# A change to a kernel

A Trainium2 kernel in raw Bass. Each change is traced through the code before it is run; then its result is given, and at the end why.

## The inputs

From the reference program:

~~~python
D_MODEL = 1024
BATCH = 1
SEQ = 512
DEPTH = 1
CHUNK = 64
Q_BLOCK = 128
NORM_EPS = 1e-6
MASK_VALUE = -1e30
TINY = 1e-30
MIX_WIDTH = D_MODEL
HGRN_HEADS = 4
HGRN_WIDTH = MIX_WIDTH // 4
HGRN_KEY_DIM = HGRN_WIDTH // HGRN_HEADS
HGRN_VAL_DIM = HGRN_WIDTH // HGRN_HEADS
POOL_WINDOWS = (2, 4, 8, 16)
POOL_GROUPS = len(POOL_WINDOWS)
POOL_WIDTH = MIX_WIDTH // 4
POOL_GROUP_DIM = POOL_WIDTH // POOL_GROUPS
FOX_HEADS = 8
FOX_WIDTH = MIX_WIDTH // 2
FOX_HEAD_DIM = FOX_WIDTH // FOX_HEADS
IN_WIDTHS = (HGRN_WIDTH, HGRN_WIDTH, HGRN_WIDTH, HGRN_WIDTH,
             POOL_WIDTH, POOL_WIDTH,
             FOX_WIDTH, FOX_WIDTH, FOX_WIDTH, FOX_WIDTH, FOX_HEADS)
IN_WIDTH = int(sum(IN_WIDTHS))
IN_SPLIT_POINTS = tuple(int(v) for v in np.cumsum(IN_WIDTHS)[:-1])
RWKV_HEAD = 64
RWKV_HEADS = D_MODEL // RWKV_HEAD
RWKV_DIM = RWKV_HEADS * RWKV_HEAD
DECAY_LORA = 64
ICLR_LORA = 64
GATE_LORA = 160
GN_EPS = 64e-5
RWKV_COLS = sum(RWKV_SPLIT)
NSA_HEAD = 64
CONV_W = 3
def setup_inputs(seed=0):
    out = dict(first_inputs(seed))
    for name, value in second_inputs(seed + 1).items():
        if name != "x":
            out[name + "_2"] = value
    return out
def setup_inputs(seed=0):
    import zlib
    import numpy as np
    out = dict(_drawn_inputs(seed))
    spreads = {}
    factors = {'rwkv_a0_2': 2.791, 'rwkv_ln_b_2': 4.801, 'cmp_pos_k_2': 8.0, 'ffn_conv_b_2': 4.124}
    for name, (base, spread) in spreads.items():
        noise = np.random.default_rng([zlib.crc32(name.encode()), seed]).standard_normal(out[name].shape)
        drawn = base * np.exp(spread * noise) if base else spread * noise
        out[name] = __import__('jax').numpy.asarray(drawn.astype(out[name].dtype))
    for name, factor in factors.items():
        out[name] = (out[name] * factor).astype(out[name].dtype)
    return out
~~~

## The kernel

This version passes the check below. Parts that the changes do not touch are left out, as marked.

~~~python
import concourse.bass as bass
from concourse import mybir
from contextlib import ExitStack
FP32 = mybir.dt.float32
FP32R = mybir.dt.float32r
ALU = mybir.AluOpType
ACT = mybir.ActivationFunctionType
AX = mybir.AxisListType
P = 128
T = 512
TT = T // P
D = 1024
# ... lines 13 to 56 left out
def build_program(nc, d, x_saved, fc_saved, out):
    with ExitStack() as ctx:
# ... lines 59 to 154 left out
        lo_wa, lo_g1, lo_g2 = view(at, T), view(at + 512, T), view(at + 1024, T)
        at += 1536
        lora_w, g2_a, g2_b = view(at, D), view(at + 1024, D), view(at + 2048, D)
# ... lines 158 to 178 left out
        both = (slice(0, DH), slice(DH, P))
# ... lines 180 to 198 left out
        g_q, t3_q = (b_h.rearrange("p n t -> p (n t)"), k_h.rearrange("p n t -> p (n t)"))
        g_q, t3_q = (x.rearrange("p (c x) -> p c x", c=TT) for x in (g_q, t3_q))
# ... lines 201 to 297 left out
            jobs(("p1", name), TT if name in ("i", "v") else 1)
            if name in LEVEL_AFTER:
                jobs(("hl", LEVEL_AFTER[name]), 4 if LEVELS[LEVEL_AFTER[name]] == 64 else 2)
            if name in STATE_AFTER:
                jobs(("hs", STATE_AFTER[name]), 1)
            if name == "i":
                jobs("hk", 2)
        first_of_all_banks = total[0]
        attention_jobs("fox", FOX_HEADS * TT // 4, True)
        jobs("y1", 8)
        jobs("n2", KT)
        jobs("lora", 3)
        J = {}
        def job(*key):
            J[key] = total[0]
            total[0] += 1
        def twice(q, *kinds):
            for kind in kinds:
                for n in range(2):
                    job(q, kind, n)
        for q in range(4):
            if q == 0:
                job(q, "k", 0)
            twice(q, "decay", "a")
            job(q, "k", 1)
            job(q, "r", 0)
            job(q, "ss")
            job(q, "r", 1)
            twice(q, "kk")
            job(q, "v", 0)
            if q:
                twice(q - 1, "out")
            job(q, "v", 1)
            twice(q, "tb", "tk", "low")
            for c in range(TT):
                for x in range(2):
                    job(q, "gram", c, x)
            twice(q, "tv")
            job(q, "bonus")
            for lev, kinds in enumerate((("pa", "pb"), ("pa", "pb", "pd"), ("pa", "pd"))):
                for g in range(2):
                    for kind in kinds:
                        job(q, kind, g, lev)
            for g in range(2):
                job(q, "pd", g, 3)
                job(q, "x0", g)
            for g in range(2):
                job(q, "mx", g)
                job(q, "mu", g, 0)
            twice(q, "ta")
            for g in range(2):
                job(q, "my", g, 0)
# ... lines 350 to 356 stand in the diff
                job(q, "w", c)
# ... lines 358 to 364 stand in the diff
            job(q, "st")
        jobs("kcvc", 4)
        twice(3, "out")
        for n in range(8):
            job("q", n)
            for key in ((), ("hidden", 0), ("hidden", 1), ("blocks", 0), ("blocks", 1), ("gates", 0), ("gates", 1), ())[n:n + 1]:
                if key:
                    job(*key)
        job("cs", 0)
        def block_jobs(i):
            for m in range(3):
                job("cv", i, m)
            if i < TT - 1:
                job("cs", i + 1)
        jobs("ks", 2)
        block_jobs(0)
        jobs("vs", 4)
        block_jobs(1)
        jobs("kw", 2)
        block_jobs(2)
        jobs("vw", 4)
        block_jobs(3)
        attention_jobs("nsa", NSA_HEADS * TT // 2)
        jobs("merge", 32)
        jobs("y2", 8)
        jobs("n3", KT)
        jobs("ff", 44)
        jobs("y3", 8)
        def ra(q, kind, n=0):
            return J[q, kind, n]
        full = [sem(f"bank_full{b}") for b in range(BANKS)]
        free = [sem(f"bank_free{b}") for b in range(BANKS)]
        def bank_use(j):
            if j < first_of_all_banks:
                return j % FEW_BANKS, j // FEW_BANKS
            b, n = (j - first_of_all_banks) % BANKS, (j - first_of_all_banks) // BANKS
            return b, n + ((first_of_all_banks - b + FEW_BANKS - 1) // FEW_BANKS if b < FEW_BANKS else 0)
        def ps(j):
            return bank[bank_use(j)[0]][:, :]
        def wait_full(eng, j):
            b, n = bank_use(j)
            eng.wait_ge(full[b], n + 1)
        def wait_read(eng, j):
            b, n = bank_use(j)
            eng.wait_ge(free[b], n + 1)
        def claim(pe, j):
            b, n = bank_use(j)
            if n:
                pe.wait_ge(free[b], n)
            elif b >= FEW_BANKS:
                pe.wait_ge(sem("hg_taken"), b - FEW_BANKS + 1)
        def cols(w, a, b):
# ... lines 417 to 423 left out
        def add_use(loads, k, width, cuts, releases):
# ... lines 425 to 428 left out
            for (ks, cs), (how, value) in zip(cuts, releases):
# ... lines 430 to 434 left out
                if how == "job":
                    piece_of[value] = p
                    use_of[value] = n
        def channels(job, *loads, apart=1):
            width = sum(src.shape[2] for _, src in loads)
            cuts = [(slice(0, KT), slice(a, min(a + P, width))) for a in range(0, width, P)]
            add_use(loads, KT, width, cuts, [("job", job + apart * n) for n in range(len(cuts))])
        def tokens(job, w, a, width, rows=D, by_tile=False):
# ... lines 443 to 445 left out
            while k < rows // P:
                nk = min(2 * per_piece, rows // P - k)
                src = w[k * P:(k + nk) * P, a:a + width].rearrange("(k p) c -> p k c", p=P)
                cuts = [(slice(x, x + per_piece), slice(0, width)) for x in range(0, nk, per_piece)]
                ends = []
                for n in range(len(cuts)):
                    if k + (n + 1) * per_piece + held >= rows // P:
                        ends.append(("job", job + TT - 1))
# ... lines 454 to 458 left out
            for i in range(TT - 1):
                piece_of[job + i] = piece_of[job + TT - 1]
# ... lines 461 to 513 left out
        def wait_released(eng, p):
            how, value = released[p]
            if how == "job":
# ... lines 517 to 538 left out
        L_RW = plan_loads("rwkv", [(lora_w, d["c_lora_w"]), (g2_a, d["rwkv_g2_2"][0:128, :]),
                                   (g2_b[96:128], d["rwkv_g2_2"][128:160, :]),
# ... lines 541 to 562 left out
        def fox_quad(k):
            i, units = tile_of(k), []
            for tile in (2 * (k // TT), 2 * (k // TT) + 1):
                for x in range(2):
                    half, h = slice(x * DH, x * DH + DH), 2 * tile + x
# ... lines 568 to 570 left out
        def nsa_quad(k):
            p, i, units = k // TT, tile_of(k), []
            for keys, v in ((k_s, v_s), (k_w, v_w)):
                for x in range(2):
                    half, g = slice(x * DH, x * DH + DH), 2 * (p // 4) + x
# ... lines 576 to 597 left out
        def _(sp):
# ... lines 599 to 631 left out
            for i in range(TT):
                for hf in range(2) if i == TT - 1 else (None,):
                    part = slice(0, D) if hf is None else slice(512 * hf, 512 * hf + 512)
# ... lines 635 to 638 left out
        def _(pe):
            def mm(o, w, x, first=True, last=True):
                return pe.matmul(o, w, x, start=first, stop=last)
            def fill(j, ins):
                ins.then_inc(full[bank_use(j)[0]], 1)
            def transposes(j, tiles, width=P):
                claim(pe, j)
                for i, t in enumerate(tiles):
                    ins = pe.transpose(ps(j)[:, i * P:(i + 1) * P], t, ident)
                fill(j, ins)
            def mm3(o, w, x, first, last):
                mm(o, w[0], x[0], first, False)
                mm(o, w[0], x[1], False, False)
                return mm(o, w[1], x[0], False, last)
# ... lines 653 to 658 left out
            def to_channels(j, x, turned=None):
                w = take_piece()
                claim(pe, j)
# ... lines 662 to 666 left out
                fill(j, ins)
            def to_tokens(j0, x, width, ready=None, by_tile=False):
                k0, kt = 0, x[0].shape[1]
                while k0 < kt:
# ... lines 671 to 678 left out
                    for i, m in order:
                        if k0 == 0:
                            claim(pe, j0 + i)
# ... lines 682 to 686 left out
                        if k0 + nk * (m + 1) == kt:
                            fill(j0 + i, ins)
# ... lines 689 to 691 left out
            def norm(n, xn):
                first = FEW_BANKS if n == 0 else KT
                for ks in (range(first), range(first, KT)):
                    for i in range(TT):
                        pe.wait_ge(sem("norm_scaled"), TT * n + i + 1)
                        for k in ks:
                            j = base["n%d" % (n + 1)] + k
                            if i == 0:
                                claim(pe, j)
                            ins = pe.transpose(ps(j)[:, i * P:(i + 1) * P], xn[:, i, k * P:(k + 1) * P], ident)
                            if i == TT - 1:
                                fill(j, ins)
            def attend(name, between=()):
                order = base[name]
                done, quads, quad, probs, pt = ATT[name]
                def scores(s, b):
# ... lines 708 to 710 left out
                    for x in range(2):
                        if b == 0 or not shared(s):
                            claim(pe, order["S", s, 2 * b + x])
                    for x in range(2):
                        q, keys, _ = quad(s)[2 * b + x]
                        j = order["S", s, 2 * b + x]
                        ins = mm(ps(j)[:, at_:at_ + w], q, keys, True, name == "nsa")
                        if last and name == "nsa":
                            fill(j, ins)
                    if name == "fox":
                        for x in range(2):
                            j = order["S", s, 2 * b + x]
                            ins = mm(ps(j)[:, at_ + w - P:at_ + w], ident_r, mask_r, False, True)
                            if last:
                                fill(j, ins)
# ... lines 726 to 730 left out
                for s in range(quads + 3):
# ... lines 732 to 737 left out
                    if s >= 3:
# ... lines 739 to 743 left out
                        claim(pe, j)
                        units = quad(k)
                        for b in range(2):
                            for n in range(tile_of(k) + 1):
                                for x in range(2):
                                    ins = mm(ps(j)[x * DH:x * DH + DH, b * P:(b + 1) * P], units[2 * b + x][2][n],
                                             pt[:, (4 * k + 2 * b + x) % 8, n * P:(n + 1) * P], n == 0, n == tile_of(k))
                        pe.wait_ge(sem("factors_ready"), done + k + 1)
                        for b in range(2):
                            for x in range(2):
                                ins = mm(ps(j)[x * DH:x * DH + DH, 256 + b * P:256 + (b + 1) * P],
                                         across(factors(k)[:, 2 * b + x:2 * b + x + 1]), ident)
                        fill(j, ins)
# ... lines 757 to 764 left out
            def level_products(i):
# ... lines 766 to 771 left out
                if LEVELS[i] != 64:
                    j = base["hl", i]
                    for x in range(2):
                        claim(pe, j + x)
                    for c in range(TT):
                        for n in range(2):
                            at_ = (2 * c + n) * DH
                            for x in range(2):
                                half = slice(x * DH, x * DH + DH)
                                for z in range(2):
                                    tok = slice(c * P + z * DH, c * P + z * DH + DH)
                                    ins = mm(ps(j + x)[z * DH:z * DH + DH, at_:at_ + DH], k[half, n, tok], q[half, n, tok])
                                if c == TT - 1 and n == 1:
                                    fill(j + x, ins)
                    return
                for pair in range(2):
                    j = base["hl", i] + 2 * pair
                    for x in range(2):
                        claim(pe, j + x)
                    for m in range(4):
                        c, n = 2 * pair + m // 2, m % 2
                        for x in range(2):
                            half = slice(x * DH, x * DH + DH)
                            tok = slice(c * P, (c + 1) * P)
                            ins = mm(ps(j + x)[:, m * P:(m + 1) * P], k[half, n, tok], q[half, n, tok])
                            if m == 3:
                                fill(j + x, ins)
            for name in P1:
# ... lines 800 to 810 left out
                if name in STATE_AFTER:
# ... lines 812 to 817 left out
                    claim(pe, j)
                    for n in range(2):
                        ch = slice(n * P, (n + 1) * P)
                        ins = mm(ps(j)[:, ch], hk_keys[:, n, c, :], hv_tok[:, c, ch])
                    fill(j, ins)
# ... lines 823 to 826 left out
            for n in range(2):
                for c in range(TT):
                    tok = slice(c * P, (c + 1) * P)
                    if c:
                        mm(bank[6 + n][:, tok], hg_state[:, c - 1, n, :], hg_q[:, n, tok], True, False)
                    for x in range(2):
                        ins = mm(bank[6 + n][x * DH:x * DH + DH, tok],
# ... lines 834 to 836 left out
            def by_head(j, src):
                claim(pe, j)
                for c in range(TT):
                    for n in range(2):
                        ins = mm(ps(j)[:, 4 * c + 2 * n:4 * c + 2 * n + 2], src[:, n, c * P:(c + 1) * P], head_sel)
                fill(j, ins)
            def spread(j, scale, n):
                claim(pe, j)
                for c in range(TT):
                    for x in range(2):
                        at_ = 4 * c + 2 * n + x
                        ins = mm(ps(j)[x * DH:x * DH + DH, c * P:(c + 1) * P], across(scale[:, at_:at_ + 1]), ident)
                fill(j, ins)
            def hg_squares():
# ... lines 851 to 853 left out
                for c in range(2):
                    j = fox["pool", c]
                    claim(pe, j)
                    fill(j, mm(ps(j), pool_w[:, c, :], pool_s[:, c, 16:528]))
            def hg_spread():
                pe.wait_ge(sem("hg_scale"), 1)
                for n in range(2):
                    spread(fox["spread", n], hg_stat, n)
            for name in P1:
                if name[0:2] in ("qc", "kc"):
                    wait_read(pe, base["p1", name])
            for i in range(TT):
                wait_read(pe, base["p1", "v"] + i)
            pe.wait_ge(sem("mask_ready"), 1)
            attend("fox", (hg_squares, hg_spread))
            project_out("y1", (mix_hi, mix_lo), "mix_lo")
            norm(1, norm_2)
            for n in range(3):
                to_channels(base["lora"] + n, h_both, None if n else "n2")
            to_channels(J[0, "k", 0], h_both)
            have(pe, "rwkv")
            pe.wait_ge(sem("lora_ready"), 1)
            heads = [(n, x, 2 * n + x, both[x]) for n in range(2) for x in range(2)]
            def plain(t):
                return lambda z, c, h: t[both[z], c, h, :]
            def b_gram(z, c, h):
                return gram_a(z)[both[z], c, h, :]
            def pair_of_tiles(j, g, w, x):
                left, right = (t if t is b_gram else plain(t) for t in (w, x))
                claim(pe, j)
                for c in (2 * g, 2 * g + 1):
                    for h in range(4):
                        at_ = (4 * (c % 2) + h) * DH
                        for z in range(2):
                            ins = mm(ps(j)[both[z], at_:at_ + DH], left(z, c, h), right(z, c, h))
                fill(j, ins)
            def values_of_keys(j, g):
                claim(pe, j)
                for c in (2 * g, 2 * g + 1):
                    for h in range(4):
                        at_ = (4 * (c % 2) + h) * DH
                        for z in range(2):
                            other = both[1 - z]
                            ins = mm(ps(j)[both[z], at_:at_ + DH], gram_a(z)[other, c, h, :], uv[other, z, c, h * DH:(h + 1) * DH])
                fill(j, ins)
            def turned(j, g, w):
                claim(pe, j)
                for c in (2 * g, 2 * g + 1):
                    for h in range(4):
                        at_ = (4 * (c % 2) + h) * DH
                        for z in both:
                            ins = mm(ps(j)[z, at_:at_ + DH], w[z, c, h, :], ident[z, z])
                fill(j, ins)
            def rwkv_out(q):
# ... lines 908 to 913 stand in the diff
                return ins
            for q in range(4):
                for kind, half in (("decay", slice(0, 64)), ("a", slice(64, 128))):
                    for n in range(2):
                        j = J[q, kind, n]
                        c0 = (2 * q + n) * P
                        claim(pe, j)
                        fill(j, mm(ps(j), lora_w[half, c0:c0 + P], lo_wa[half, :]))
                to_channels(J[q, "k", 1], h_both)
                to_channels(J[q, "r", 0], h_both)
                pe.wait_ge(sem("kk_squares"), 2 * (q + 1))
                by_head(J[q, "ss"], t1_q)
                to_channels(J[q, "r", 1], h_both)
                w_v = take_piece()
                claim(pe, J[q, "v", 0])
                some_channels(J[q, "v", 0], w_v, range(3))
                pe.wait_ge(sem("kk_scale"), q + 1)
                for n in range(2):
                    spread(J[q, "kk", n], kk_stat, n)
                fill(J[q, "v", 0], some_channels(J[q, "v", 0], w_v, range(3, KT)))
                if q:
                    rwkv_out(q - 1)
                to_channels(J[q, "v", 1], h_both)
                pe.wait_ge(sem("operands_ready"), 2 * q + 1)
                for kind, src in (("tb", b_h), ("tk", k_h)):
                    for n in range(2):
                        transposes(J[q, kind, n], [src[:, n, i * P:(i + 1) * P] for i in range(TT)])
                pe.wait_ge(sem("operands_ready"), 2 * (q + 1))
                for x in range(2):
                    claim(pe, J[q, "low", x])
                for c in range(TT):
                    for n in range(2):
                        at_ = (2 * c + n) * DH
                        for x in range(2):
                            for z in both:
                                tok = slice(c * P + z.start, c * P + z.stop)
                                ins = mm(ps(J[q, "low", x])[z, at_:at_ + DH], a_r[both[x], n, c, 0, z], b_h[both[x], n, tok])
                            if c == TT - 1 and n == 1:
                                fill(J[q, "low", x], ins)
                for c in range(TT):
                    for x in range(2):
                        claim(pe, J[q, "gram", c, x])
                    for n in range(2):
                        for m, src in enumerate((b_h, k_h)):
                            for x in range(2):
                                j = J[q, "gram", c, x]
                                for z in range(2):
                                    at_ = 256 * n + P * z
                                    tok = slice(c * P + z * DH, c * P + z * DH + DH)
                                    ins = mm(ps(j)[both[z ^ m], at_:at_ + P], src[both[x], n, tok], a_r[both[x], n, c, :, both[z]])
                                if n == 1 and m == 1:
                                    fill(j, ins)
                pe.wait_ge(sem("mixed"), 3 + 6 * (q + 1))
                for n in range(2):
                    transposes(J[q, "tv", n], [v_q[:, n, c * P:(c + 1) * P] for c in range(TT)])
                by_head(J[q, "bonus"], t1_q)
                for g in range(2):
                    pe.wait_ge(sem("powers_started"), 2 * q + g + 1)
                    for c in (2 * g, 2 * g + 1):
                        for x in range(2):
                            wait_read(pe, J[q, "gram", c, x])
                    pair_of_tiles(J[q, "pa", g, 0], g, b_gram, pw_even)
                    pair_of_tiles(J[q, "pb", g, 0], g, pw_even, b_gram)
                for g in range(2):
                    wait_read(pe, J[q, "pa", g, 0])
                    wait_read(pe, J[q, "pb", g, 0])
                    pair_of_tiles(J[q, "pa", g, 1], g, pwt, pw_odd)
                    pair_of_tiles(J[q, "pb", g, 1], g, pw_odd, pwt)
                    pe.wait_ge(sem("inv_started"), 2 * q + g + 1)
                    pair_of_tiles(J[q, "pd", g, 1], g, pw_odd, invt)
                for g in range(2):
                    wait_read(pe, J[q, "pa", g, 1])
                    wait_read(pe, J[q, "pb", g, 1])
                    pair_of_tiles(J[q, "pa", g, 2], g, pwt, pw_even)
                    wait_read(pe, J[q, "pd", g, 1])
                    pair_of_tiles(J[q, "pd", g, 2], g, pw_even, invt)
                pe.wait_ge(sem("v_centred"), q + 1)
                for g in range(2):
                    wait_read(pe, J[q, "pa", g, 2])
                    wait_read(pe, J[q, "pd", g, 2])
                    pair_of_tiles(J[q, "pd", g, 3], g, pw_odd, invt)
                    values_of_keys(J[q, "x0", g], g)
                for g in range(2):
                    wait_read(pe, J[q, "pd", g, 3])
                    turned(J[q, "mx", g], g, invt)
                    pe.wait_ge(sem("between_ready"), 4 * q + g + 1)
                    pair_of_tiles(J[q, "mu", g, 0], g, e_m[0], invt)
                for n in range(2):
                    transposes(J[q, "ta", n], [a_r[:, n, c, 0, :] for c in range(TT)])
                for g in range(2):
                    wait_read(pe, J[q, "mx", g])
                    wait_read(pe, J[q, "mu", g, 0])
                    pair_of_tiles(J[q, "my", g, 0], g, inv, mid)
                    pair_of_tiles(J[q, "mz", g], g, mid, inv)
                for g in range(2):
# ... lines 1009 to 1021 stand in the diff
                    pair_of_tiles(J[q, "my", g, 1], g, inv, mid)
                for n in range(2):
                    wait_read(pe, J[q, "ta", n])
                for c in range(TT):
                    if c % 2 == 0:
                        wait_read(pe, J[q, "my", c // 2, 1])
                        wait_read(pe, J[q, "x0", c // 2])
                    j = J[q, "w", c]
                    claim(pe, j)
                    for h in range(4):
                        for z in both:
                            ins = mm(ps(j)[z, h * P:(h + 1) * P], invt[z, c, h, :], x_a[z, c, h, :])
                    fill(j, ins)
                for kind in ("tb", "tk"):
                    for n in range(2):
                        wait_read(pe, J[q, kind, n])
                for g in range(2):
                    for z in range(2):
                        claim(pe, J[q, "e", g, z])
                    for c in (2 * g, 2 * g + 1):
                        wait_read(pe, J[q, "w", c])
                        for n in range(2):
                            at_ = 256 * n + P * (c % 2)
                            for z in range(2):
                                j = J[q, "e", g, z]
                                for x in range(2):
                                    h = 2 * n + x
# ... lines 1049 to 1054 stand in the diff
                    for n in range(2):
                        at_ = P * 2 * n + DH * c
                        for z in range(2):
                            j = J[q, "s", z]
                            for x in range(2):
                                ch = slice((2 * n + x) * DH, (2 * n + x + 1) * DH)
# ... lines 1061 to 1066 stand in the diff
                o = {}
                for x in range(2):
                    claim(pe, J[q, "y", x])
                    for c in range(TT):
                        for n in range(2):
                            o[c, n, x] = ps(J[q, "y", x])[:, (2 * c + n) * DH:(2 * c + n + 1) * DH]
                for c in range(TT):
                    for n, x, h, _ in heads:
                        for z in range(2):
                            ins = mm(o[c, n, x][both[z]], gram_r(z)[:, c, h, :], uv[:, z, c, h * DH:(h + 1) * DH], c == 0 and n == 0,
                                     False)
                ins.then_inc(sem("y_started"), 1)
                st = J[q, "st"]
                claim(pe, st)
                if q < 3:
                    some_channels(J[q + 1, "k", 0], w_next, (0,))
                for z in range(2):
                    wait_read(pe, J[q, "s", z])
                def state_before(m):
                    return s_part[:, 0, :, 0, :] if m == 1 else s_all[:, m - 2]
                def y_of_states(ms):
                    for n in range(2):
                        for x in range(2):
                            for m in ms:
                                c, z = m // 2, m % 2
                                ins = mm(o[c, n, x][both[z]], a_r[both[x], n, c, 1, both[z]], state_before(m)[both[x], n, :],
                                         False, m >= 6 and n == 1)
                            if ms[-1] == 7 and n == 1:
                                fill(J[q, "y", x], ins)
                for m in range(1, 8):
                    c, z = m // 2, m % 2
                    wait_read(pe, J[q, "e", c // 2, z])
                    if m == 7:
                        wait_read(pe, st)
                    elif m > 1:
                        pe.wait_ge(sem("state_ready"), 5 * q + m - 1)
                    if m < 7:
                        for n in range(2):
                            for x in both:
                                ins = mm(ps(st)[x, n * DH:(n + 1) * DH], m_all[x, z, n, c, :], state_before(m)[x, n, :])
                        if m < 6:
                            ins.then_inc(sem("state_full"), 1)
                        else:
                            fill(st, ins)
                    if m == 1:
                        pe.wait_ge(sem("y_started"), q + 1)
                    if m in (3, 5, 7):
                        y_of_states((1, 2, 3) if m == 3 else (m - 1, m))
                    if q < 3 and m < 7:
                        some_channels(J[q + 1, "k", 0], w_next, (m,))
                if q < 3:
                    fill(J[q + 1, "k", 0], some_channels(J[q + 1, "k", 0], w_next, (7,)))
            for n in range(4):
                to_channels(base["kcvc"] + n, h_both)
            rwkv_out(3)
            def hidden(m):
# ... lines 1123 to 1127 left out
                claim(pe, j)
                for t in range(16):
                    ins = mm(ps(j)[:, 0:5 * CMP_N], w1[:, t, :], x[:, :, t % 8, t // 8:t // 8 + CMP_N], t == 0, t == 15)
                fill(j, ins)
            def block_keys():
                j = J["blocks", 0]
                pe.wait_ge(sem("hidden_ready"), 1)
                claim(pe, j)
                fill(j, mm(ps(j)[0:64, 0:128], w2k, hid_k.rearrange("p g n -> p (g n)")))
            def block_tokens():
                j = J["blocks", 1]
                pe.wait_ge(sem("hidden_ready"), 2)
                claim(pe, j)
                for y in range(2):
                    ins = mm(ps(j)[:, y * DH:(y + 1) * DH], hid2[:, y, :], w2v)
                fill(j, ins)
            def gate_channels():
                j = J["gates", 0]
                pe.wait_ge(sem("gate_lo"), 1)
                claim(pe, j)
# ... lines 1148 to 1150 left out
                fill(j, ins)
            def gate_tokens():
                j = J["gates", 1]
                wait_read(pe, J["gates", 0])
                claim(pe, j)
                for i in range(TT):
                    ins = mm(ps(j)[:, 48 * i:48 * i + 48], gates_raw[0:48, i * P:(i + 1) * P], ident[0:48, 0:48])
                fill(j, ins)
# ... lines 1159 to 1169 left out
            def block_scores(i):
                j = J["cs", i]
                claim(pe, j)
                for p in range(8):
                    ins = mm(ps(j)[:, p * DH:(p + 1) * DH], q_n[:, p, i * P:(i + 1) * P], k_bd[:, p // 4, :])
                fill(j, ins)
            def block_values(i):
# ... lines 1177 to 1179 left out
                for m in range(2):
                    claim(pe, J["cv", i, 1 + m])
                for b in range(4):
                    for m, half in enumerate(both):
                        ins = mm(ps(J["cv", i, 1 + m])[:, b * P:(b + 1) * P], v_bd[half, b // 2, :],
                                 c_pt[half, i % 2, b * P:(b + 1) * P])
                        if b == 3:
                            fill(J["cv", i, 1 + m], ins)
# ... lines 1188 to 1220 left out
        def _(act):
# ... lines 1222 to 1231 left out
            def copy_out(j, o, scale=1.0, width=512, parts=slice(0, P)):
                wait_full(act, j)
                read(j, run(o, ps(j)[parts, 0:width], ACT.Copy, scale=scale))
# ... lines 1235 to 1308 left out
            for name in P1:
# ... lines 1310 to 1325 left out
                elif kind == "i":
                    for i in range(TT):
                        copy_out(j + i, hv_tok[:, i, :], width=256)
                elif kind == "u":
                    copy_out(j, u_b[:, n, :])
                elif kind == "qc":
                    copy_out(j, q_c[:, n, :], scale=-DH ** -0.5)
                elif kind == "kc":
                    copy_out(j, k_c[:, n, :])
# ... lines 1335 to 1337 left out
                else:
                    for i in range(TT):
                        copy_out(j + i, v_c[:, i, :])
# ... lines 1341 to 1356 left out
                elif name == "i":
                    for n in range(2):
                        copy_out(base["hk"] + n, hk_tok[:, n, :])
# ... lines 1360 to 1425 left out
            run(lo_g1, lo_g1, ACT.Sigmoid)
            run(lo_g2, lo_g2, ACT.Sigmoid).then_inc(sem("lora_ready"), 1)
# ... lines 1428 to 1430 left out
            def to_pair(j, g, o):
                copy_out(j, o[:, 2 * g:2 * g + 2].rearrange("p c h x -> p (c h x)"))
            def rwkv_out(q):
                for n in range(2):
                    copy_out(J[q, "out", n], oa_t[:, 2 * q + n, :])
# ... lines 1436 to 1447 left out
            for q in range(4):
# ... lines 1449 to 1452 left out
                        read(j, run(dst[:, n, :], ps(j), ACT.Sigmoid, bias=params(bias, 2 * q + n)))
                act.wait_ge(sem("mixed"), 3 + 6 * q + 1)
                run(t1_q[:, 0, :], k_q[:, 0, :], ACT.Square, scale=params("k_k", 2 * q)).then_inc(sem("kk_squares"), 1)
                mix_of(q, "k", 1)
                stream_to(J[q, "r", 0])
                act.wait_ge(sem("mixed"), 3 + 6 * q + 2)
                run(t1_q[:, 1, :], k_q[:, 1, :], ACT.Square, scale=params("k_k", 2 * q + 1)).then_inc(sem("kk_squares"), 1)
                act.wait_ge(sem("decay_sums"), q + 1)
                run(pi_q, b_q, ACT.Exp, bias=stat[:, 33:34], scale=-LOG_DECAY)
                run(pp_q, pp_q, ACT.Exp, bias=stat[:, 32:33], scale=LOG_DECAY)
                run(last_p, b_q.rearrange("p n (c t) -> p (n c) t", t=CHUNK)[:, :, CHUNK - 1], ACT.Exp, scale=LOG_DECAY)
                run(pm_q, b_q, ACT.Exp, bias=stat[:, 32:33], scale=LOG_DECAY).then_inc(sem("decays_ready"), 1)
                mix_of(q, "r", 0)
                stream_to(J[q, "r", 1])
                if q:
                    root("gn", q - 1, stat[:, 56:72], stat[:, 56:72])
                wait_read(act, J[q, "ss"])
                run(kk_stat, kk_stat, ACT.Sqrt).then_inc(sem("kk_root"), 1)
                mix_of(q, "r", 1)
                mix_of(q, "v", 0)
                stream_to(J[q, "v", 1])
                if q:
                    rwkv_out(q - 1)
                mix_of(q, "v", 1)
                if q:
                    act.wait_ge(sem("gates_ready"), q)
                for m, kind in enumerate(("tb", "tk", "tv")):
                    for n in range(2):
                        j, ch = J[q, kind, n], slice(n * P, (n + 1) * P)
                        wait_full(act, j)
                        src = ps(j).rearrange("p (c x) -> p c x", c=TT)
                        if kind == "tv":
                            ins = run(v_tok[:, :, ch], src, ACT.Copy)
                        else:
                            for z in range(2):
                                ins = run(bk_tok[both[z ^ m], z, :, ch], src[both[z]], ACT.Copy)
                        read(j, ins)
                for lev in range(3):
                    for g in range(2):
                        to_pair(J[q, "pa", g, lev], g, pw_even if lev == 1 else pw_odd)
                    if lev == 0:
                        stream_to(ra(q + 1, "k") if q < 3 else base["kcvc"])
                for g in range(2):
                    to_heads(J[q, "x0", g], x_a[:, 2 * g:2 * g + 2, :, 0:DH].rearrange("p c h v -> p (c h) v"))
                for g in range(2):
                    to_pair(J[q, "mx", g], g, inv)
                    to_pair(J[q, "mu", g, 0], g, mid)
                for n in range(2):
                    j = J[q, "ta", n]
                    wait_full(act, j)
                    read(j, run(x_a[:, :, 2 * n:2 * n + 2, DH:P],
                                ps(j).rearrange("p (c x k) -> p c x k", c=TT, x=2), ACT.Copy))
# ... lines 1505 to 1511 stand in the diff
                    src = ps(j).rearrange("p (h x) -> p h x", h=4)
                    run(w_k[:, c], src[:, :, DH:P], ACT.Copy)
# ... lines 1514 to 1519 stand in the diff
                    stream_to(J[q + 1, "k", 1])
                for x in range(2):
                    wait_read(act, J[q, "y", x])
                run(sq_q, y_q, ACT.Square).then_inc(sem("gn_squared"), 1)
            act.wait_ge(sem("gates_ready"), 4)
            root("gn", 3, stat[:, 56:72], stat[:, 56:72])
            for m, dst in enumerate((xk, xv)):
                for n in range(2):
                    j = base["kcvc"] + 2 * m + n
                    stream_to(j)
                    wait_full(act, j)
                    halves_ = (slice(0, DH), slice(DH, P))
                    for x, src in enumerate(halves_):
                        by_block = ps(j)[src, :].rearrange("p (m t y) -> p y t m", t=8, y=2)
                        for y, half in enumerate(halves_):
                            ins = run(dst[half, 2 * n + x], by_block[:, y], ACT.Copy)
                    read(j, ins)
            rwkv_out(3)
            def gelu(m):
                act.wait_ge(sem("gelu_arg"), m + 1)
                run(hs, h2, ACT.Sigmoid, scale=1.5957691216057308).then_inc(sem("gelu_sig"), 1)
            for n in range(8):
                if n in (2, 3):
                    gelu(n - 2)
                stream_to(J["q", n])
                if n == 3:
                    have(act, "nsa")
                    hi_of("gate", gl_hi, gl_w)
                copy_out(J["q", n], q_n[:, n, :], scale=-DH ** -0.5)
                if n == 3:
                    j = J["blocks", 0]
                    wait_full(act, j)
                    act.wait_ge(sem("keys_zero"), 1)
                    for g in range(4):
                        x = g % 2
                        ins = run(k_bd[x * DH:x * DH + DH, g // 2, x * 32:x * 32 + 32], ps(j)[0:64, g * 32:(g + 1) * 32],
                                  ACT.Copy, scale=-1.0)
                    read(j, ins)
                if n == 5:
                    wait_full(act, J["gates", 0])
                    read(J["gates", 0], run(gates_raw[0:48, :], ps(J["gates", 0])[0:48, :], ACT.Copy))
            j = J["gates", 1]
            wait_full(act, j)
            read(j, run(gates.rearrange("p i b h -> p i b h"), ps(j)[:, 0:192].rearrange("p (i h b) -> p i b h", i=TT, h=16),
                        ACT.Sigmoid))
            def keys_out(name, k):
                for m in range(2):
                    j = base[name] + m
                    stream_to(j)
                    copy_out(j, k[:, m, :])
            def block_exp(i):
                act.wait_ge(sem("cmp_shifted"), i + 1)
                run(c_sc[:, i % 2, :], c_sc[:, i % 2, :], ACT.Exp).then_inc(sem("cmp_exp"), 1)
            def block_out(i):
                if i >= 2:
                    wait_full(act, J["cv", i - 2, 2])
                copy_out(J["cv", i, 0], c_pt[:, i % 2, :])
# ... lines 1577 to 1580 left out
            def values_out(name, v):
                stream_to(base[name])
                for i in range(TT):
                    copy_out(base[name] + i, v[:, i, :], width=256)
# ... lines 1585 to 1632 left out
            for n in range(11):
                for m in range(4):
# ... lines 1635 to 1638 left out
                    copy_out(base["ff"] + u, ff_pad[:, u % 4, 2:514])
# ... lines 1640 to 1657 left out
        def _(pool):
# ... lines 1659 to 1672 left out
            for c in range(2):
                a, b = pool_pad[:, c], pool_s[:, c]
                after(pool.tensor_tensor(b[:, 16:528], a[:, 16:528], a[:, 15:527], ALU.add))
                if c == 0:
                    up = slice(64, 128)
# ... lines 1678 to 1687 left out
            pool.memset(g2_b[0:96, :], 0.0)
            have(pool, "rwkv")
            def scale_output(q):
                pool.wait_ge(sem("gates_ready"), q + 1)
                pool.wait_ge(sem("y_scaled"), q + 1)
                after(pool.tensor_tensor(y_q, y_q, g_q, ALU.mult))
                pool.tensor_tensor(y_q, y_q, t3_q, ALU.add).then_inc(sem("rwkv_o_ready"), 1)
            for q in range(4):
# ... lines 1696 to 1704 left out
                for g in range(2):
# ... lines 1706 to 1708 left out
                    two = slice(2 * g, 2 * g + 2)
# ... lines 1710 to 1731 left out
                after(pool.tensor_tensor(t3_q, t3_q, g_q, ALU.mult))
                pool.tensor_tensor(g_q, g_q, over(ln_q[:, 0, :], TT), ALU.mult).then_inc(sem("gates_ready"), 1)
            scale_output(3)
        @block.vector
        def _(dve):
# ... lines 1737 to 1781 left out
            def residual(name, n, y, gain, done, xn=None):
                def with_gain(j, i, part):
                    return tt(y[:, i, part], ps(j), gain[:, part], ALU.mult)
                lo, hi = slice(0, 512), slice(512, D)
# ... lines 1786 to 1792 left out
                for i in range(TT + 1):
                    if i < TT:
# ... lines 1795 to 1800 left out
                        for part in (lo, hi) if xn is None and i == TT - 1 else (slice(0, D),):
# ... lines 1802 to 1863 left out
            def level_take(i):
# ... lines 1865 to 1877 left out
                for x in range(2):
# ... lines 1879 to 1883 left out
                    for z in range(2):
                        part = slice(z * DH, z * DH + DH)
# ... lines 1886 to 1968 left out
            def fox_finish(k, j):
                tiles, tok = slice(2 * (k // TT), 2 * (k // TT) + 2), slice(tile_of(k) * P, (tile_of(k) + 1) * P)
                o = mix_t[:, 4 + 2 * (k // TT):6 + 2 * (k // TT), tok]
                two = ps(j).rearrange("p (m b t) -> p m b t", m=2, b=2)
                m = mark(tt(o, two[:, 0], silu_gc[:, tiles, tok], ALU.mult))
# ... lines 1974 to 2024 left out
            for n, o in enumerate((lo_wa, lo_g1, lo_g2)):
# ... lines 2026 to 2046 left out
            for q in range(4):
# ... lines 2048 to 2157 left out
                for g in range(2):
                    two = slice(2 * g, 2 * g + 2)
# ... lines 2160 to 2358 left out
def _constants():
# ... lines 2360 to 2388 left out
    tok = (np.arange(TT)[None, :, None] * P + np.arange(P)[:, None, None]).astype(f)
    seen = (16 * n + 31 <= tok) & (n < CMP_N)
    slopes = 2.0 ** (-8.0 * np.arange(1, 17) / 16)
    bias = -slopes.astype(f)[None, None, :, None] * (tok - (16 * n + 15.5).astype(f))[:, :, None, :]
# ... lines 2393 to 2398 left out
def _layouts(a):
# ... lines 2400 to 2423 left out
    for g in range(4):
        s = slice((g % 2) * DH, (g % 2) * DH + DH)
# ... lines 2426 to 2456 left out
~~~

## The check

Each version is built for the chip and then run in the instruction-level simulator with its race detector on. The run must end, and the outputs must be finite and agree with the reference within bounds. A version can fail by a data race, a semaphore race, a deadlock, NaN or inf, wrong values, a read of memory that it has not written, or a refusal by the build. The simulator fills memory that was never written with NaN and refuses most reads of bytes that still belong to an earlier tile.

## Change 1, to the kernel above

~~~diff
--- before.py
+++ after.py
@@ -350,7 +350,6 @@
                 job(q, "mz", g)
             for g in range(2):
                 job(q, "mu", g, 1)
-                job(q, "g", g)
             for g in range(2):
                 job(q, "my", g, 1)
             for c in range(TT):
@@ -358,7 +357,9 @@
             for g in range(2):
                 for z in range(2):
                     job(q, "e", g, z)
+            job(q, "g", 0)
             twice(q, "s")
+            job(q, "g", 1)
             if q < 3:
                 job(q + 1, "k", 0)
             twice(q, "y")
@@ -908,6 +909,14 @@
                 pe.wait_ge(sem("rwkv_o_ready"), q + 1)
                 for n in range(2):
                     transposes(J[q, "out", n], [y_q[:, c, n * P:(n + 1) * P] for c in range(TT)])
+            def gates_part(q, g):
+                j = J[q, "g", g]
+                claim(pe, j)
+                for c in range(2):
+                    tok = slice((2 * g + c) * P, (2 * g + c + 1) * P)
+                    mm(ps(j)[:, c * 256:(c + 1) * 256], lo_g1[:, tok], g2_a[:, 256 * q:256 * q + 256], True, False)
+                    ins = mm(ps(j)[:, c * 256:(c + 1) * 256], lo_g2[:, tok], g2_b[:, 256 * q:256 * q + 256], False, True)
+                fill(j, ins)
             def some_channels(j, w, ks):
                 for k in ks:
                     ins = mm3(ps(j), [v[:, k, :] for v in w], [v[:, k, :] for v in h_both], k == 0, k == KT - 1)
@@ -1009,13 +1018,6 @@
                     wait_read(pe, J[q, "my", g, 0])
                     pe.wait_ge(sem("between_ready"), 4 * q + g + 3)
                     pair_of_tiles(J[q, "mu", g, 1], g, e_m[1], invt)
-                    j = J[q, "g", g]
-                    claim(pe, j)
-                    for c in range(2):
-                        tok = slice((2 * g + c) * P, (2 * g + c + 1) * P)
-                        mm(ps(j)[:, c * 256:(c + 1) * 256], lo_g1[:, tok], g2_a[:, 256 * q:256 * q + 256], True, False)
-                        ins = mm(ps(j)[:, c * 256:(c + 1) * 256], lo_g2[:, tok], g2_b[:, 256 * q:256 * q + 256], False, True)
-                    fill(j, ins)
                 for g in range(2):
                     wait_read(pe, J[q, "mu", g, 1])
                     wait_read(pe, J[q, "mz", g])
@@ -1049,6 +1051,7 @@
                                     ins = mm(ps(j)[both[x], at_:at_ + P], w_k[both[z], c, h, :], keys_and_reads(z, c, h))
                                 if c == 2 * g + 1 and n == 1:
                                     fill(j, ins)
+                gates_part(q, 0)
                 for z in range(2):
                     claim(pe, J[q, "s", z])
                 for c in range(TT):
@@ -1061,6 +1064,7 @@
                                 ins = mm(ps(j)[both[x], at_:at_ + DH], bk_tok[:, z, c, ch], uv[:, z, c, ch])
                             if c == TT - 1 and n == 1:
                                 fill(j, ins)
+                gates_part(q, 1)
                 if q < 3:
                     w_next = take_piece()
                     claim(pe, J[q + 1, "k", 0])
@@ -1505,7 +1509,6 @@
                 phase_loads(act, "ln", L_LN[q])
                 for g in range(2):
                     to_pair(J[q, "mu", g, 1], g, mid)
-                    copy_out(J[q, "g", g], g_q[:, 2 * g:2 * g + 2, :].rearrange("p c x -> p (c x)"))
                 for c in (0, 2):
                     j = J[q, "w", c]
                     wait_full(act, j)
@@ -1514,6 +1517,8 @@
                     for z in range(2):
                         ins = run(uv[both[z], z, c].rearrange("p (h v) -> p h v", h=4), src[both[z], :, 0:DH], ACT.Copy)
                     read(j, ins)
+                for g in range(2):
+                    copy_out(J[q, "g", g], g_q[:, 2 * g:2 * g + 2, :].rearrange("p c x -> p (c x)"))
                 y_out(q)
                 if q < 3:
                     mix_of(q + 1, "k", 0)
~~~

### Trace

1. Hunks in diff order.
- Job table: both `job(q, "g", g)` leave the mu-1 loop. "g",0 is now numbered after the four "e" jobs and "g",1 after the two "s" jobs. Job numbers, and so PSUM banks and `full`/`free` counts, move.
- `gates_part(q, g)` is added to the PE block: one claim, four matmuls on `lo_g1`, `lo_g2`, `g2_a`, `g2_b`, one fill.
- The inline gate matmuls in the mu-1 loop go.
- `gates_part(q, 0)` goes between the "e" and "s" matmuls, `gates_part(q, 1)` after "s".
- ACT: the "g" `copy_out` leaves the mu-1 loop.
- ACT: it returns after the copies of w0 and w2, before `y_out(q)`. It writes `g_q`, which views `b_h`.

2. Numbering, counting from "my",0,0 = 0.
Old: my 0, mz 1, my 2, mz 3, mu 4, g0 5, mu 6, g1 7, my 8 and 9, w 10 to 13, e 14 to 17, s 18 and 19, k' 20, y 21 and 22, st 23.
New: my and mz 0 to 3, mu 4 and 5, my 6 and 7, w 8 to 11, e 12 to 15, g0 16, s 17 and 18, g1 19, k' 20, y 21 and 22, st 23.
The total is unchanged, so everything from k' onward keeps its number, and so do the distances k0 to k1 and r0 to r1 that `channels(..., apart=...)` may depend on. `first_of_all_banks` comes earlier and stays. For q = 3 there is no k', and both versions lose the same one.

3. Does the PE claim in the order of the numbers? It issues w0 to w3, e00, e01, e10, e11, `gates_part(q, 0)`, both s claims, `gates_part(q, 1)`, the k' claim, y0, y1, st. That is 8 to 23 in order. Each bank's n-th claim therefore matches its n-th fill.

4. placeholder A claim of job j waits for the read of job j−8.
- mu at 4 and 5 wait for −4 and −3, which are mx1 and mu10. Both have already been waited for in the my/mz loop.
- my,1 at 6 and 7 wait for ta0 and ta1, which ACT copies before its mu-1 copies.
- w0 to w3 wait for my00, mz0, my10, mz1. PE has already waited for the reads of all of these before w.
- e00 to e11 wait for mu01, mu11, my01, my11. The my,1 reads are already demanded by `wait_read(pe, J[q, "my", c // 2, 1])`.
- g0 waits for w0; s0, s1 for w1, w2; g1 for w3. `wait_read(pe, J[q, "w", c])` inside the e loop already covers all four.
- k' waits for e00, y0 for e01, y1 for e10, st for e11.
The last line is new. Formerly k', y0, y1, st waited for w2, w3, e00, e01.

5. Can the new wait of st on e11 close a cycle? `claim(pe, st)` precedes the first state product. Whatever reads e11 must not need `state_full` first. All four e jobs are filled before g0 is claimed, so the reader has its data. The printed loop waits for `J[q, "e", c // 2, z]` at each m, which does not by itself show that e10 and e11 are read before the first state step. The reader's loop is in the left-out DVE lines, so its order cannot be fixed here. Nothing printed has it wait for the state chain first, so no cycle can be drawn from these lines, but the dependence is a real tightening.

6. ACT against PE. ACT now runs mu01, mu11, w0, w2, then waits for full g0 and full g1. For g0 the PE needs w0 to w3 read: ACT has read w0 and w2 by then, and w1 and w3 belong to another reader. For g1 the PE also needs s issued, whose claims are w1 and w2, and its operands `uv` and `bk_tok`. The half `uv[both[z], z, c]` is written by the w copies, the other half stands since PE's wait on `v_centred`, and `bk_tok` is written by the tb and tk copies, each waited for. ACT at g1 is thus not waiting for anything that waits for `y_out`. `take_piece()` for k' follows g1, and its stream was issued in ACT at `lev == 0`. No loop results between these two engines.

7. Removed waits. The old g0 and g1 claims waited for mu10 and ta1. mu10 is explicitly waited for in the loop before, and ta by `wait_read(pe, J[q, "ta", n])` ahead of w. Nothing printed relied on the removed claims.

8. Is `g_q` overwritten too early? It shares memory with `b_h`, which PE reads in tb, "low" and gram. All these were issued before the powers, and ACT's write now follows jobs later still, so the margin has grown. `b_h` is rewritten in the next q; Pool's product on `g_q` signals `gates_ready`, and `scale_output` reads it again after `y_scaled`. The move does not shift those.

9. Is `g_q` read too early? Pool does `tensor_tensor(t3_q, t3_q, g_q, ALU.mult)`. The write is now later, so Pool's wait matters. If it waits for the read of `J[q, "g", g]`, `bank_use` follows the new number. The lines just before that product are left out. No printed line substitutes another event, so no race can be named. `read(j, ...)` in `copy_out` still ties the increment to the ACT copy.

10. Deadlock through Pool: `gates_ready` q+1 now comes after g1. The printed waits on it are in `scale_output`, in ACT's next-q tv copies (`gates_ready`, q), and after the loop (`gates_ready`, 4). All come after ACT has copied g1, so ACT does not wait for itself.

11. The matmuls in `gates_part`. Columns 0:256 and 256:512 of one bank, each a start-and-add pair. The second pair's start clears written-bits of the whole bank, as the Trainium skill's PSUM page states for `first_mm`. By then the first pair is complete, and clearing leaves its data. The output is 512 fp32 columns in all, one bank. `lo_g1` and `lo_g2` stand since `lora_ready`; `g2_a` and `g2_b` since `have(pe, "rwkv")`.

12. Late reads for q = 3: `g2_a` and `lo_g1` are read slightly later. The printed successor work, kcvc, is issued after g1 and st. What guards a load into that region is left out.

13. Next q. decay0, decay1, a0, a1 claim g0, s0, s1, g1 instead of e10, e11, s0, s1. ACT copies g before it starts the next q, and the s reads were waited for before the state chain. Those are satisfiable.

14. Weighing. Numbering, claim order, operands, arithmetic and the ACT order hold. The riskiest new points are the st claim on e11 and Pool's read of `g_q`. The first is supported by e being filled ahead of everything that claims its banks. The second is supported by the per-job `read` that a wait on "g" would follow. Neither shows a fault in printed lines, so the version is expected to pass; a hang would be the likeliest failure.

Verdict before the run: it passes the check (chance of passing: 75 in 100).

### Result

The version passed the check. It also gave the right result on a Trainium2 chip.

## Why change 1 passed

A near version deadlocked:

~~~text
DeadlockException: Deadlock detected!
simulate(): machine quiescent with 27 timeline(s) still parked — deadlock:
  Core 0: ACT waits for PE, PE waits for ACT.
  Core 0: ACT is stuck at I-12412 (Activation, kernel.py:1231): ban
~~~

From that version to this one:

~~~diff
--- before.py
+++ after.py
@@ -1052,4 +1052,5 @@
                                 if c == 2 * g + 1 and n == 1:
                                     fill(j, ins)
+                gates_part(q, 0)
                 for z in range(2):
                     claim(pe, J[q, "s", z])
@@ -1064,4 +1065,5 @@
                             if c == TT - 1 and n == 1:
                                 fill(j, ins)
+                gates_part(q, 1)
                 if q < 3:
                     w_next = take_piece()
~~~

The job table reserves "g",0 after the "e" jobs and "g",1 after "s", and ACT runs `copy_out(J[q, "g", g], ...)` before `y_out(q)`. `copy_out` begins with `wait_full(act, j)`, and the printed incrementer for those two jobs is `fill(j, ins)` inside `gates_part`. So both calls must run, each in table order among the jobs of its bank.

They do. Counting from "my",0,0 as 0, PE claims e at 12 to 15, g0 at 16, s at 17 and 18, g1 at 19 and k' at 20, each bank in table order. The inputs of g0 and g1 need nothing that ACT does after the copies.

The near version lacks exactly `gates_part(q, 0)` and `gates_part(q, 1)`, while the jobs and the ACT copies remain. No fill for g0 comes, so ACT parks at an Activation; the text cut at `ban` is likely a `bank_full` semaphore. PE in turn waits for ACT, as the message says; likely at the claim of the next "decay",0 (job 24), which needs job 16 of the same bank read. The message names the two engines but neither job.

The deciding rule is in the code: the jobs of one bank must each be claimed, filled and read once, in table order, since `bank_use` turns the number into a bank and a count.

The trace in hindsight. The forecast was right. Steps 2, 3 and 6 decided it: recounted, g0 is job 16 and g1 job 19, PE claims 8 to 23 in order, and ACT waits for full g0 and g1 only after w0 and w2; no printed line makes PE need later ACT work to fill them. Step 11 says too much of `g2_b`: the printed load covers only rows 96 to 127, and rows 0 to 95 come from `pool.memset(g2_b[0:96, :], 0.0)`, which `have(pe, "rwkv")` is not shown to cover; the move only makes the read later. Step 10 puts ACT's wait on `gates_ready` in the tv copies, but it stands before the whole tb, tk and tv loop, which does not change its conclusion. The claims in step 4, and those in step 13 (jobs 24 to 27 on 16 to 19), also recount correctly.

Steps 5, 6, 9 and 12 rested on left-out lines: the reader of the e jobs, the reader of w1 and w3, Pool's wait before `t3_q * g_q`, and the guard on later loads. The pass shows no deadlock and no detected race there in the simulator, and the chip run gave right values; neither shows which lines do the guarding.

To carry over. When a PSUM job is moved in a kernel that numbers its bank uses from one table, check that the table entry, the claim and fill, and the reader all moved together, and that the consumer's wait needs nothing issued after it. An entry whose fill is missing parks its reader.
